# A change to a kernel

A Trainium2 kernel in Tile. Each change is traced through the code before it is run; then its result is given, and at the end why.

## The inputs

From the reference program:

~~~python
D_MODEL = 1024
BATCH = 1
SEQ = 256
DEPTH = 2
N_MIXERS = 2
ROPE_THETA = 500000.0
ROT_DIM = 16
Q_BLOCK = 128
NORM_EPS = 1e-6
NEG_INF = -1e30
DA_HEAD_DIM = 64
DA_V_DIM = 2 * DA_HEAD_DIM
DA_HEADS = D_MODEL // DA_V_DIM
NSA_HEAD_DIM = 64
NSA_HEADS = D_MODEL // NSA_HEAD_DIM
NSA_KV_GROUPS = 2
NSA_HEADS_PER_GROUP = NSA_HEADS // NSA_KV_GROUPS
NSA_CMP_BLOCK = 32
NSA_CMP_STRIDE = 16
NSA_CMP_HIDDEN = 4 * NSA_HEAD_DIM
NSA_SEL_BLOCK = 64
NSA_TOP_N = 16
NSA_WINDOW = 512
NSA_FORCE = 1e4
NSA_IN_DIM = NSA_HEADS * NSA_HEAD_DIM + 6 * NSA_KV_GROUPS * NSA_HEAD_DIM + 3 * NSA_HEADS
MOE_GROUPS = 4
MOE_EXPERTS_PER_GROUP = 8
MOE_EXPERTS = MOE_GROUPS * MOE_EXPERTS_PER_GROUP
MOE_TOP_K = 2
MOE_HIDDEN = D_MODEL // 4
HEAD_DIM = 64
D_MIX = D_MODEL
GROUP_W = D_MIX // 4
N_HEADS_A = GROUP_W // HEAD_DIM
N_HEADS_B = GROUP_W // HEAD_DIM
N_GROUPS_C = 4
N_GROUPS_D = 4
MOBA_BLOCK = 256
MOBA_TOPK = 3
QBLOCK = 128
ROPE_DIM = HEAD_DIM // 4
SGU_CHUNK = 128
D_FF = 2816
def setup_inputs(seed=0):
    out = dict(first_inputs(seed))
    for name, value in second_inputs(seed + 1).items():
        if name != "x":
            out[name + "_2"] = value
    return out
def setup_inputs(seed=0):
    import zlib
    import numpy as np
    out = dict(_drawn_inputs(seed))
    spreads = {}
    factors = {'diff_lambda': 7.032,
     'diff_subln_g': 4.088,
     'nsa_cmp_pos': 27.484,
     'nsa_cmp_b1': 31.457,
     'moe_b_group': 22.791,
     'moe_b_expert': 22.981,
     'b_forget_2': 64.0,
     'sgu_ln_g_2': 8.0,
     'sgu_ln_b_2': 31.315,
     'sgu_b_2': 3.593,
     'conv_b_2': 6.704,
     'pool_scale_2': 3.676}
    for name, (base, spread) in spreads.items():
        noise = np.random.default_rng([zlib.crc32(name.encode()), seed]).standard_normal(out[name].shape)
        drawn = base * np.exp(spread * noise) if base else spread * noise
        out[name] = __import__('jax').numpy.asarray(drawn.astype(out[name].dtype))
    for name, factor in factors.items():
        out[name] = (out[name] * factor).astype(out[name].dtype)
    return out
~~~

## The kernel

This version passes the check below. Parts that the changes do not touch are left out, as marked.

~~~python
import math
from contextlib import ExitStack
import numpy as np
import concourse.bass as bass
import concourse.tile as tile
from concourse import mybir
F32 = mybir.dt.float32
F32R = mybir.dt.float32r
BF16 = mybir.dt.bfloat16
I32 = mybir.dt.int32
U32 = mybir.dt.uint32
AF = mybir.ActivationFunctionType
OP = mybir.AluOpType
AX = mybir.AxisListType
PSUM = bass.MemoryType.PSUM
S = 256
D = 1024
KT = D // 128
# ... lines 19 to 23 left out
DFF = 2816
NE = 32
MAGIC = 12582912.0
RING, T1, T2 = 7, 9, 6
NSPLIT = 2
# ... lines 29 to 37 stand in the diff
                  ("ada_b1", 48), ("nsa_cmp_pos", 32), ("ln1_g_2", 16), ("ln1_b_2", 16), ("ln2_g_2", 16), (None, 256),
                  ("conv_b_2", 88), ("ln2_b_2", 16), ("final_g", 8), ("diff_subln_g", 1), ("nsa_cmp_b1", 4),
                  ("sgu_b_2", 8), (None, 384),
                  ("conv_w_2", 264), ("pool_scale_2", 4)):
    if _name is None:
# ... lines 43 to 47 left out
NS = 4
ND = NE - NS
# ... lines 50 to 54 left out
def _quad(rs, s=0):
    return [(32 * i, 32, r, s) for i, r in enumerate(rs)]
STATIC = [_pair(ND, ND + 1), _pair(ND + 2, ND + 3)]
PASSES = [_quad(range(8, 12)), _quad(range(12, 16)), _quad(range(24, 28)), _heavy(0), _pair(5, 6),
          _quad(range(16, 20)), _pair(3, 4), _heavy(1), _quad(range(20, 24)), [(0, 64, 2, 0), (64, 32, 2, 64), (96, 32, 7, 0)]]
REST = [[_heavy(0, 128), _heavy(1, 128), [(0, 64, 2, 96), (64, 32, 2, 160)]],
        [_pair(3, 4, 64), [(0, 32, 5, 64), (32, 32, 6, 64), (64, 32, 7, 32), (96, 32, 8, 32)],
         _quad(range(9, 13), 32), _quad(range(13, 15), 32)],
        [x for e in range(ND, NE) for x in (_heavy(e, 64), [(0, 64, e, 192)])]]
REST_RANKS = [(0, 3), (3, 15), (ND, NE)]
def shape_constants():
    p = np.arange(128)
    cf = np.zeros((128, C_END), np.float32)
    cf[:, C_ID:C_ID + 128] = np.eye(128)
    cf[:, C_NEG:C_NEG + 128] = np.where(p[None, :] > p[:, None], np.float32(NEG), 0)
    cf[:, C_UINC:C_UINC + 128] = p[:, None] <= p[None, :]
    inv_freq = (np.float32(500000.0) ** (-np.arange(0, 16, 2, dtype=np.float32) / np.float32(16))).astype(np.float32)
    pos = np.arange(S, dtype=np.float32)
    ang = pos[:, None] * inv_freq[None, :]
    cos, sin = np.cos(ang).astype(np.float32), np.sin(ang).astype(np.float32)
# ... lines 75 to 81 stand in the diff
    cf[:, C_KR:C_KR + 32] = np.where(e < NS, -16384 * (1 + e), 31 - e)
    cf[:, C_KC:C_KC + 64] = np.where(q % 32 < NS, -16384 * (1 + q % 32), 31 - q % 32)
    cf[:, C_EC] = p % 32
    cf[:, C_CAP:C_CAP + 32] = CAP
    cf[:, C_M8:C_M8 + 8] = p[:, None] % 8 == np.arange(8)[None, :]
    cf[:, C_G8:C_G8 + 240] = np.arange(240)[None, :] == 112 + p[:, None] // 8
    tq = p[:, None] + np.arange(2)[None, :] * 128
    n = np.arange(16)
    ok = (16 * n[None, None, :] + 31 <= tq[:, :, None]) & (n < 15)
    cf[:, C_CMPN:C_CMPN + 32] = np.where(ok, 0, np.float32(NEG)).reshape(128, 32)
    cf[:, C_CMPM:C_CMPM + 32] = ok.reshape(128, 32)
    cf[:, C_BLK:C_BLK + 8] = (p[:, None] // 16) == np.arange(8)[None, :]
    cf[:, C_LSEL:C_LSEL + 4] = (p[:, None] < 8) & (p[:, None] % 4 == np.arange(4)[None, :])
    t = np.arange(S)
    band = np.zeros((S, 4, S), np.float32)
    for g, win in enumerate(POOL_WINDOWS):
        cnt = np.minimum(t + 1, win).astype(np.float32)
        d = t[None, :] - t[:, None]
        band[:, g] = np.where((d >= 0) & (d < win), 1 / cnt[None, :], 0) - (d == 0)
    b = np.zeros((128, 4, 384), np.float32)
    b[:, :, :256] = band[:128]
    b[:, :, 256:] = band[128:, :, 128:]
    return {"const_f": cf, "const_band": b.reshape(128, 1536)}
def emit(tc, A, out, dbg=None):
# ... lines 106 to 108 left out
    with ctx:
        cons = ctx.enter_context(tc.tile_pool(name="cons", bufs=1))
        wp = ctx.enter_context(tc.tile_pool(name="wp", bufs=RING))
        sp = ctx.enter_context(tc.tile_pool(name="sp", bufs=2))
        hp = ctx.enter_context(tc.tile_pool(name="hp", bufs=8))
        tp = ctx.enter_context(tc.tile_pool(name="tp", bufs=2))
        ps = ctx.enter_context(tc.tile_pool(name="ps", bufs=4, space=PSUM))
        def con(shape, name, dt=F32):
            return cons.tile(shape, dt, name=name, tag=name)
        def heap(shape, name, dt=F32):
            return hp.tile(shape, dt, name=name, tag="heap")
        def tmp(shape, name, dt=F32, bufs=None):
            n = int(np.prod(shape[1:])) * (2 if dt == BF16 else 4)
            if n > 1024:
                assert n <= 2048, (name, n)
                return tp.tile(shape, dt, name=name, tag="t2k", bufs=T2)
            if n > 384:
                return tp.tile(shape, dt, name=name, tag="t1k", bufs=T1)
            return tp.tile(shape, dt, name=name, tag=name, bufs=bufs or 2)
        def bank(shape, name, tag="ps", dt=F32):
            return ps.tile(shape, dt, name=name, tag=tag, bufs=4)
# ... lines 130 to 132 left out
        mm = nc.tensor.matmul
        def copy(o, i, eng=0):
            if eng == 0:
                act(o, i, AF.Copy)
            else:
                dve.tensor_copy(o, i)
        vec = heap([128, N_VEC, 128], "vec")
        pool.memset(vec[:, 0, :], 0.0)
        pool.memset(vec[:, 1:, :], 0.0)
        cf = con([128, C_END], "cf")
        nc.sync.dma_start(cf, A["const_f"])
        xn = heap([128, 2, D], "xn")
        pi = con([128, 2], "posi", I32)
        lam = tmp([128, 4, 64], "lam")
        def vload(name, src, eng=nc.sync):
            r0 = VEC_ROWS[name]
            n = src.shape[0]
            while n:
                t, r = divmod(r0, 128)
                m = min(n, 128 - r)
                eng.dma_start(vec[r:r + m, t, :], src[src.shape[0] - n:src.shape[0] - n + m, :])
# ... lines 154 to 173 left out
        ident = cf[:, C_ID:C_ID + 128]
        identb = con([128, 128], "identb", BF16)
# ... lines 176 to 179 left out
        ustrb = con([128, 128], "ustrb", BF16)
        dve.tensor_sub(ustrb, uinc, ident)
        onesb = con([128, 128], "onesb", BF16)
        dve.memset(onesb, 1.0)
        ones = con([128, 1], "ones")
# ... lines 185 to 205 left out
        for k2 in range(KT // 2):
# ... lines 207 to 212 left out
        def wload(src, shape, name="w"):
# ... lines 214 to 225 left out
        def split(w, shape, n=NSPLIT, eng=(dve,) * 8):
# ... lines 227 to 247 left out
        def proj_nat(hh, hl, W, groups, evac, fill=None, fine=0):
            for c0, n in groups:
                for half in range(2):
                    w = wload(kp(W[512 * half:512 * half + 512, c0:c0 + n]), [128, 4, n])
                    fresh = fine > 0
                    wh, wl = first_split(w, [128, 4, n], fine == 1) if fresh else split(w, [128, 4, n])
                    fine -= 1
                    if half == 0:
                        pt = [bank([128, n], "pn", "acc") for _ in range(2)]
# ... lines 257 to 270 left out
        def proj_T(hh, hl, chunk, evac, take, korder=tuple(range(KT))):
            for j in range(4):
# ... lines 273 to 275 left out
                ps_ = [p[:, 0, :], p[:, 1, :] if j < 3 else bank([128, S], "pT", "acc")]
# ... lines 277 to 300 left out
        def ada(i, v):
            box = []
            def step(c):
# ... lines 304 to 314 left out
                row = tmp([128, 256], "adarow")
# ... lines 316 to 324 left out
        def preload(func, after):
            d = tmp([128, 1], "preload")
            act(d, after, func, scale=0.0, bias=ones)
        def moments(n, place, both=True):
            sums, seen = {}, []
            def add(eng, name, x):
# ... lines 331 to 365 left out
        def rsqrt(x, scale, eps, name="rt"):
            shape = list(x.shape)
# ... lines 368 to 385 left out
        def rows(*cols):
# ... lines 387 to 391 left out
        def affine(o, x, scale, bias, on_dve):
            if on_dve:
                dve.tensor_scalar(o, x, scale, bias, op0=OP.mult, op1=OP.add)
            else:
                act(o, x, AF.Identity, scale=scale, bias=bias)
# ... lines 397 to 430 left out
        def rope_tables():
# ... lines 432 to 441 left out
            c3 = math.floor((2 * math.pi - c1 - c2) * 2 ** 27) / 2 ** 27
# ... lines 443 to 459 left out
        def scores(qT, kz, tag):
            s1 = bank([128, 2, 256], "s1", tag)
            mm(s1, qT[:, 128:256], kz, start=True, stop=False, skip_group_check=True)
            s0 = bank([128, 2, 128], "s0", tag)
# ... lines 464 to 507 left out
        def diff_lambda():
# ... lines 509 to 512 left out
            le = tmp([128, 2], "lame")
# ... lines 514 to 517 left out
        def diff_attention(hh, hl, lamf, gate, fill, before_out):
# ... lines 519 to 540 left out
            def head_scores(h):
                s0, s1 = scores(qT[:, h, :], kz[h // 4][:, h % 4, :, :], "acc")
# ... lines 543 to 566 left out
            prev = None
            for h in range(8):
                cur = head_scores(h)
                if prev is not None:
                    head_out(h - 1, prev)
                prev = cur
# ... lines 573 to 593 left out
        def nsa_attention(hh, hl, gate, fill, before_out):
# ... lines 595 to 597 left out
            KZ = heap([128, 2, 2, S], "nkz")
            tc.keep_in_program_order(pool.memset(KZ, 0.0))
            XK = heap([128, 2, 1024], "ncx")
            X = XK[:, 0].rearrange("p (j m c) -> p j m c", j=2, m=16)
# ... lines 602 to 629 left out
            for j in range(2):
# ... lines 631 to 635 left out
                for g in range(2):
                    for half in range(2):
                        rows = slice(64 * half, 64 * half + 64)
# ... lines 639 to 693 left out
            gv = gt.rearrange("p b g h c -> p b (g h c)")
# ... lines 695 to 703 left out
            for b in range(2):
# ... lines 705 to 709 left out
                dve.tensor_add(sc, p.rearrange("p h g n -> p g h n"),
                               cf[:, None, None, C_CMPN + 16 * b:C_CMPN + 16 * b + 16].to_broadcast(bc))
                mx = tmp([128, 2, 8], "cmx")
                dve.tensor_reduce(mx, sc, axis=AX.X, op=OP.max)
                dve.tensor_sub(sc, sc, mx[:, :, :, None].to_broadcast(bc))
                act(sc, sc, AF.Exp)
                dve.tensor_mul(sc, sc, cf[:, None, None, C_CMPM + 16 * b:C_CMPM + 16 * b + 16].to_broadcast(bc))
                sm = tmp([128, 2, 8], "csm")
                dve.tensor_reduce(sm, sc, axis=AX.X, op=OP.add)
                dve.tensor_scalar(sm, sm, 1e-30, None, op0=OP.max)
                dve.reciprocal(sm, sm)
                dve.tensor_mul(sm, sm, gt[:, b, :, :, 0])
                dve.tensor_mul(sc, sc, sm[:, :, :, None].to_broadcast(bc))
                p2 = bank([128, 2, 128], "pct")
                for g in range(2):
                    nc.tensor.transpose(p2[:, g, :], sc[:, g].rearrange("p h n -> p (h n)"), ident)
                dve.tensor_copy(PcT[:, :, b * 128:(b + 1) * 128], p2)
            oh, ol = hilo(None, [128, 8, S], "no")
            def head_scores(h, g):
                s0, s1 = scores(qT[:, h, :], KZ[:, g], "acc")
                mask(s0, s1)
                p0, p1, r = softmax(s0, s1)
# ... lines 732 to 734 left out
            def pair_out(h, pp):
# ... lines 736 to 752 left out
                act(oh[:, h, :], po, AF.Copy)
                dve.tensor_sub(ol[:, h, :], po, oh[:, h, :])
            for h in range(8):
                pp = [head_scores(h, g) for g in range(2)]
                if h == 7:
                    preload(AF.Sqrt, pp[1][1][:, 1, 0:1])
# ... lines 759 to 769 left out
        def router_loads(i):
            wr[i] = con([128, KT, LG], "wr")
            br_[i] = con([128, LG], "br")
            pool.memset(wr[i], 0.0)
            pool.memset(br_[i], -3e38)
# ... lines 775 to 779 left out
            nc.sync.dma_start(br_[i][:, 8:LG], bass.AP(tensor=be.tensor, offset=be.offset, ap=[[0, 128], [1, 32]]))
        def top8(x, name):
            v = tmp([128, 2, 8], name + "v", bufs=1)
            j = tmp([128, 2, 8], name + "i", U32, bufs=1)
            for b in range(2):
# ... lines 785 to 793 stand in the diff
        def eload(w, name, i, e, eng, **kw):
            kt = 2 if name == "down" else KT
            w = w.rearrange("p (k f) -> p k f", k=kt)
            eng.dma_start(w, A["moe_w_" + name][i, e].rearrange("e (p k) f -> p (e k) f", k=kt), **kw)
            return w
        def static_loads(i):
            ring = slots("w", RING) + slots("heap", 3)
            keys = [(nm, e) for P in STATIC for nm in ("gate", "up") for _, _, e, _ in P]
            keys += [("down", e) for P in STATIC for _, _, e, _ in P]
            return ring, {(nm, r): eload(w, nm, i, slice(r - ND, r - ND + 1), nc.sync)
                          for w, (nm, r) in zip(ring, keys)}
        def router(i):
# ... lines 806 to 808 left out
            for c, v in ((0, a), (1, sh)):
                dve.tensor_mul(B8[:, :, c, :], v[:, :, None].to_broadcast([128, KT, 8]),
                               cf[:, None, C_M8:C_M8 + 8].to_broadcast([128, KT, 8]))
            pa = bank([128, 2, 8], "pa2")
            for k in range(KT):
                mm(pa, cf[:, C_G8 + 112 - 16 * k:C_G8 + 240 - 16 * k], B8[:, k], start=(k == 0), stop=(k == KT - 1))
            as2 = tmp([128, 2, 8], "as2", bufs=1)
            dve.tensor_copy(as2, pa)
            wra = tmp([128, KT, LG], "wra")
            dve.tensor_mul(wra, wr[i], a[:, :, None].to_broadcast([128, KT, LG]))
            pb = bank([128, LG], "plb")
            for k in range(KT):
                mm(pb, sh[:, k:k + 1].to_broadcast([128, 128]), wr[i][:, k, :], start=(k == 0), stop=(k == KT - 1))
            lgb = tmp([128, LG], "lgb", bufs=1)
            dve.tensor_add(lgb, pb, br_[i])
            box = []
            squares = moments(1, lambda: [(box[0][:, :, LG], False)])
            def take(k):
                if not box:
                    box.append(bank([128, 2, LG + 1], "plg"))
                pl = box[0]
                for b in range(2):
                    mm(pl[:, b, 0:LG], XT[:, k, 128 * b:128 * b + 128], wra[:, k, :], start=(k == 0 and b == 0),
                       stop=(k == KT - 1), skip_group_check=True)
                squares(k)
            return as2, lgb, box, take
        def moe(i, gate, prepared):
            as2, lgb, (pl,), _ = prepared
            ring, statics = static_loads(i)
            rt = rstd(pl[:, :, LG], EPS)
            lg = tmp([128, 2, LG], "lg", bufs=1)
            for b in range(2):
                dve.scalar_tensor_tensor(lg[:, b, :], pl[:, b, 0:LG], rt[:, b:b + 1], lgb, op0=OP.mult, op1=OP.add)
            hn = [heap([128, 2, D], f"hn{s}", F32R) for s in "hl"]
            xs = heap([128, 2, D], "xs")
            for b in range(2):
                for c in range(2):
                    p = bank([128, 512], "phn")
                    for q in range(4):
                        nc.tensor.transpose(p[:, q * 128:(q + 1) * 128], XT[:, 4 * c + q, b * 128:(b + 1) * 128], ident)
                    pv = p.rearrange("t (p k) -> t k p", k=KT)
                    hv, lv, xv = (x[:, b, :].rearrange("t (k p) -> t k p", k=KT)[:, :, 64 * c:64 * c + 64]
                                  for x in (*hn, xs))
# ... lines 852 to 876 stand in the diff
            mm(pq[:, 0:32], onesb[0:1, 0:64], keyb[:, 0:32], start=False, stop=True, skip_group_check=True)
            for b in range(2):
                mm(pq[:, 32:33], memb[:, b].rearrange("p c e -> p (c e)"), b32[:, 0:1], start=False, stop=False,
                   skip_group_check=True)
            mm(pq[:, 32:33], keyb[:, 32:96], onesb[0:1, 0:1], start=False, stop=True, skip_group_check=True)
            for b in range(2):
                mm(pq[:, 33:34], memb[:, b].rearrange("p c e -> p (c e)"), onesb[:, 0:1], start=False, stop=(b == 1),
# ... lines 884 to 889 left out
            dve.tensor_reduce(erank, krow, axis=AX.X, op=OP.add)
            Q2 = tmp([64, 64], "Q2", bufs=1)
            dve.tensor_scalar(Q2, cf[0:64, C_IB:C_IB + 64], erank, None, op0=OP.is_equal)
            pid = bank([1, 2, 32], "pid")
            mm(pid[:, 0, :], cf[0:64, C_EC:C_EC + 1], Q2[:, 0:32], start=True, stop=True, skip_group_check=True)
            mm(pid[:, 1, :], kcol[:, 1:2], Q2[:, 0:32], start=False, stop=True, skip_group_check=True)
            ids = tmp([1, 2, 32], "ids", I32, bufs=1)
            dve.tensor_copy(ids, pid)
            short = tmp([1, 32], "short", bufs=1)
            dve.tensor_sub(short, pid[:, 1, :], cf[0:1, C_CAP:C_CAP + 32])
            over = tmp([1, 4], "over", bufs=1)
            for c, (lo, hi) in enumerate([(0, NE)] + REST_RANKS):
                dve.tensor_reduce(over[:, c:c + 1], short[:, lo:hi], axis=AX.X, op=OP.max)
# ... lines 903 to 1011 stand in the diff
                return nc.values_load(ids[0:1, c, r:r + 1], engines=[engine], min_val=0, max_val=(NE - 1, S)[c],
                                      skip_runtime_bounds_check_because="a place in a permutation of the experts, or a"
                                      " number of tokens")
            slot = [0]
            ring_order = []
            def load(nm, r):
                if (nm, r) in statics:
                    return statics[nm, r]
                if slot[0] == 0:
                    new = slots("whi", 2) + slots("wlo", 2)
# ... lines 1022 to 1026 left out
                slot[0] += 1
                SP = mybir.EngineType.SP
                if r >= ND:
                    return eload(w, nm, i, slice(r - ND, r - ND + 1), nc.sync)
                kw = {"cond": reg(1, r, SP) > 0} if r >= COND else {}
                return eload(w, nm, i, bass.ds(reg(0, r, SP), 1), nc.sync, **kw)
# ... lines 1033 to 1046 stand in the diff
                    dve.memset(p, 0.0)
                w = [{r: load(nm, r) for r in experts(blocks)} for nm in ("gate", "up")]
                tiles = [id(x.tensor) for y in w for x in y.values()]
                assert len(set(tiles)) == len(tiles)
                for g in range(2):
                    for k in range(KT):
# ... lines 1053 to 1058 stand in the diff
                yl = tmp([128, 512], "yl", F32R)
                act(yh, p, AF.Copy)
                dve.tensor_sub(yl, p, yh)
                for mq in range(4):
                    m = 4 * dh + mq
                    c = slice(128 * mq, 128 * mq + 128)
                    mm(acc[m // 2][:, m % 2, :], yl[:, c], PT, start=(not started[0] and m % 2 == 0), stop=False,
                       skip_group_check=True)
                    mm(acc[m // 2][:, m % 2, :], yh[:, c], PT, start=False, stop=last, skip_group_check=True)
                started[0] = started[0] or dh == 1
            def hidden_T(a):
                pa = bank([128, 2, 128], "paT")
                for f in range(2):
                    nc.tensor.transpose(pa[:, f, :], a[:, f, :], ident)
# ... lines 1073 to 1075 left out
            def down(P, last):
                blocks, a, PT = P
                if last:
                    preload(AF.Sqrt, a[:, 0, 0:1])
                wd = {r: load("down", r) for r in experts(blocks)}
                aT = hidden_T(a)
                for dh in range(2):
                    p = bank([128, 512], "py")
                    if covered(blocks) < 128:
                        dve.memset(p, 0.0)
                    for f in range(2):
                        for row, M, r, s0 in blocks:
                            mm(p[row:row + M, :], aT[:, f, row:row + M], wd[r][:, f, 512 * dh:512 * dh + 512],
                               start=(f == 0), stop=(f == 1), skip_group_check=True)
                    scatter(p, dh, PT, last)
                    if last:
                        for m in range(4 * dh, 4 * dh + 4):
                            ev(m, acc[m // 2][:, m % 2, :])
# ... lines 1094 to 1100 stand in the diff
                    return eload(rest_w[0], nm, i, e, pool)
                p = bank([128, 2, 256], "pgu")
                if covered(blocks) < 128:
                    dve.memset(p, 0.0)
                for g, nm in enumerate(("gate", "up")):
                    for e in experts(blocks):
                        w = rload(nm, e)
                        for row, M, r, s0 in blocks:
                            for k in range(KT if r == e else 0):
                                mm(p[row:row + M, g, :], hg[:, k, row:row + M], w[:, k, :],
                                   start=(g == 0 and k == 0), stop=(k == KT - 1), skip_group_check=True)
                _, a, PT = glu(P, p)
                aT = hidden_T(a)
                py = [bank([128, 512], "py") for _ in range(2)]
                if covered(blocks) < 128:
                    for p in py:
                        dve.memset(p, 0.0)
                for e in experts(blocks):
                    w = rload("down", e)
                    for row, M, r, s0 in blocks:
                        for dh in range(2 if r == e else 0):
                            for f in range(2):
                                mm(py[dh][row:row + M, :], aT[:, f, row:row + M], w[:, f, 512 * dh:512 * dh + 512],
                                   start=(f == 0), stop=(f == 1), skip_group_check=True)
                for dh in range(2):
                    scatter(py[dh], dh, PT, False)
# ... lines 1127 to 1156 stand in the diff
            return rstd(p, EPS)
        def dump(name):
            if name in dbg:
                nc.sync.dma_start(dbg[name], XT)
        def ln_scale(p):
# ... lines 1162 to 1167 left out
            dve.scalar_tensor_tensor(mu, mu, -1.0, rt, op0=OP.mult, op1=OP.mult)
            return rt, mu
        def layer_norm(p, g, b):
            rt, mu = ln_scale(p)
            r, r1 = rows(rt), rows(mu)
            hh, hl = hilo(None, [128, KT, S], "f")
            for k in range(KT):
# ... lines 1175 to 1178 left out
                affine(x, x, g[:, k:k + 1], b[:, k:k + 1], k % 2)
                pool.tensor_sub(hl[:, k, :], x, hh[:, k, :])
            return hh, hl
        def last_norm():
            p, moment = ln_moments()
            on = heap([128, 2, D], "on")
            gb = heap([128, 2, D], "gb")
            for i, nm in enumerate(("ln2_g_2", "ln2_b_2")):
                bcast(gb[:, i, :], A[nm][DEPTH - 1], D)
            def take(k):
                moment(k)
                t = bank([128, 2, 128], "pon")
                for b in range(2):
                    nc.tensor.transpose(t[:, b, :], XT[:, k, b * 128:(b + 1) * 128], ident)
                copy(on[:, :, 128 * k:128 * k + 128], t, 0)
            def finish():
                rt, mu = ln_scale(p)
                for i in range(4):
                    b, c = i // 2, slice(512 * (i % 2), 512 * (i % 2) + 512)
                    x = on[:, b, c]
                    affine(x, x, rt[:, b:b + 1], mu[:, b:b + 1], False)
# ... lines 1200 to 1203 left out
        def add_scaled(m, p):
            dve.scalar_tensor_tensor(XT[:, m, :], XT[:, m, :], ALPHA, p, op0=OP.mult, op1=OP.add)
# ... lines 1206 to 1208 left out
        def second_small(l):
            bfc, lng, lnb = con([128, 4], "bfc"), con([128, 256], "lng"), con([128, 256], "lnb")
            swT, pwz = con([128, 4, 128], "swT"), con([128, 2, 128], "pwz")
# ... lines 1212 to 1221 left out
            def finish():
                p = bank([128, 4, 128], "psw")
                for g in range(4):
                    nc.tensor.transpose(p[:, g, :], sw[:, g, :], ident)
                dve.tensor_mul(swT, p, uinc[:, None, :].to_broadcast([128, 4, 128]))
            return finish
        def mixer(l, hh, hl, rt=None):
            W = A["w_in_2"][l]
            bfc, lng, lnb, swT, pwz = second[l]
            qk2 = heap([128, 2, 2, 512], "mqk")
            qk, qkb = qk2[:, 0], qk2[:, 1]
            vq = heap([128, 2048], "mvq")
# ... lines 1234 to 1300 left out
            def gating():
                gu = gz[:, :, 0:256]
                v = gz[:, :, 256:512].rearrange("p b (g c) -> p b g c", c=64)
                b4 = [128, 2, 4, 64]
# ... lines 1305 to 1327 left out
                pt = bank([128, 2, S], "ptr")
# ... lines 1329 to 1353 left out
            def pair_scores(j):
                s0, s1 = scores(qT[:, j, :], kz[:, j, :, :], "ps")
# ... lines 1356 to 1382 left out
            prev = pair_scores(0)
# ... lines 1384 to 1389 left out
            for j in range(1, 4):
                cur = pair_scores(j)
                pair_out(j - 1, prev)
                prev = cur
# ... lines 1394 to 1400 left out
        def ffn(l, hh, hl):
# ... lines 1402 to 1412 left out
            def up(j):
                W = []
                for side in range(2):
                    c0 = DFF * side + 256 * j
                    w = wload(kp(Wu[:, c0:c0 + 256]), [128, KT, 256])
                    W.append((first_split(w, [128, KT, 256], side == 1) if j == 0 else split(w, [128, KT, 256])) + (bank([128, 2, S], "pup"),))
                sides = [(k, side) for side in range(2) for k in range(KT)]
                for parts, order in ([(0, 1), sorted(sides)], [(2,), sides]) if j == 0 else ([(0, 1, 2), sides],):
                    for k, side in order:
                        wh, wl, p = W[side]
                        for m in range(2):
                            c = slice(m * 128, m * 128 + 128)
                            mm3(p[:, m, :], wh[:, k, c], wl[:, k, c], hh[:, k, :], hl[:, k, :], k == 0 and m == 0,
                                k == KT - 1, parts)
                u = [[conv(W[side][2][:, m, :], (DFF * side) // 128 + 2 * j + m, f"cv{side}{m}") for m in range(2)]
                     for side in range(2)]
                ah = tmp([128, 2, S], "fah", F32R)
                al = tmp([128, 2, S], "fal", F32R)
                for m in range(2):
                    act(u[0][m], u[0][m], AF.Silu)
                    dve.tensor_mul(u[0][m], u[0][m], u[1][m])
                    act(ah[:, m, :], u[0][m], AF.Copy)
                    dve.tensor_sub(al[:, m, :], u[0][m], ah[:, m, :])
                if j == NJ - 1:
                    preload(AF.Sqrt, al[:, 1, 0:1])
                return ah, al
            def down(j, P, take=None):
                ah, al = P
                w = wload(kp(Wd[256 * j:256 * j + 256, :]), [128, 2, D])
                wh, wl = split(w, [128, 2, D], eng=(pool, dve) if take else (dve, dve))
                ms = (0, 2, 4, 6, 1, 3, 5, 7)
                order = [(f, m) for m in ms for f in range(2)] if take else [(f, m) for f in range(2) for m in range(KT)]
                for f, m in order:
                    c = slice(128 * m, 128 * m + 128)
                    mm3(acc[m // 2][:, m % 2, :], wh[:, f, c], wl[:, f, c], ah[:, f, :], al[:, f, :],
                        j == 0 and f == 0 and m % 2 == 0, bool(take) and f == 1)
                    if take and f == 1:
                        add_scaled(m, acc[m // 2][:, m % 2, :])
                        if m:
                            take(ms[ms.index(m) - 1])
            prev = None
            for j in range(NJ):
                cur = up(j)
                if prev is not None:
                    down(j - 1, prev)
                prev = cur
# ... lines 1459 to 1521 left out
        for k2 in range(KT // 2):
# ... lines 1523 to 1554 left out
~~~

## The check

Each version is built for the chip and then run in the instruction-level simulator with its race detector on. The run must end, and the outputs must be finite and agree with the reference within bounds. A version can fail by a data race, a semaphore race, a deadlock, NaN or inf, wrong values, a read of memory that it has not written, or a refusal by the build. The simulator fills memory that was never written with NaN and refuses most reads of bytes that still belong to an earlier tile. Tile gives a tile its slot at its first write; tiles of one tag take their slots in the order in which the code first writes them, while other ready work may be reordered; a deadlock over slots is found when the kernel is built.

## Change 1, to the kernel above

~~~diff
--- before.py
+++ after.py
@@ -29,9 +29,10 @@
 LG = 40
 TAIL = 9
 COND = 16
+IFAT = 1
 POOL_WINDOWS = (2, 4, 8, 16)
 C_ID, C_NEG, C_UINC, C_CS, C_INVF, C_IOTA, C_CMPN, C_CMPM, C_BLK, C_LSEL, C_IB, C_KR, C_KC, C_EC, C_CAP, C_M8, C_G8, C_END = \
-    np.cumsum([0, 128, 128, 128, 64, 8, 256, 32, 32, 8, 4, 64, 32, 64, 1, 32, 8, 240]).tolist()
+    np.cumsum([0, 128, 128, 128, 64, 8, 257, 32, 32, 8, 4, 64, 32, 64, 1, 32, 8, 240]).tolist()
 VEC_ROWS = {}
 _row = 0
 for _name, _n in (("c", 8), ("ada_b0", 48), ("norm_g", 32), (None, 128),
@@ -75,7 +76,7 @@
     cs = np.stack([np.concatenate([cos, cos], 1), np.concatenate([-sin, sin], 1)], 1)
     cf[:, C_CS:C_CS + 64] = cs.reshape(2, 128, 32).transpose(1, 0, 2).reshape(128, 64)
     cf[:, C_INVF:C_INVF + 8] = inv_freq
-    cf[:, C_IOTA:C_IOTA + 256] = np.arange(256)
+    cf[:, C_IOTA:C_IOTA + 257] = np.arange(257)
     q = np.arange(64)
     cf[:, C_IB:C_IB + 64] = np.where(p[:, None] // 32 == q[None, :] // 32, q[None, :] % 32, -1)
     e = np.arange(32)
@@ -785,9 +786,7 @@
                 dve.max(v[:, b, :], x[:, b, :])
             for b in range(2):
                 dve.max_index(j[:, b, :], v[:, b, :], x[:, b, :])
-            f = tmp([128, 2, 8], name + "f", bufs=1)
-            dve.tensor_copy(f, j)
-            return v, f
+            return v, j
         def slots(tag, n):
             return [{"w": wp, "whi": sp, "wlo": sp, "heap": hp}[tag].tile([128, 2048], F32, name="ew", tag=tag)
                     for _ in range(n)]
@@ -852,25 +851,28 @@
                     act(xv, pv, AF.Copy, scale=rt[:, b:b + 1])
                     act(hv, xv, AF.Copy)
                     pool.tensor_sub(lv, xv, hv)
-            iota = cf[:, C_IOTA:C_IOTA + 256]
-            gv, gf = top8(lg[:, :, 0:8], "tg")
+            iota = cf[:, C_IOTA:C_IOTA + 257]
+            gv, gi = top8(lg[:, :, 0:8], "tg")
             other = tmp([128, 2, 4], "other", bufs=1)
-            for b in range(2):
-                dve.tensor_scalar(other[:, b, :], iota[:, 0:4], gf[:, b, 0:1], -3e38, op0=OP.not_equal, op1=OP.mult)
+            dve.tensor_tensor(other, iota[:, None, 0:4].to_broadcast([128, 2, 4]), gi[:, :, 0:1].to_broadcast([128, 2, 4]),
+                              op=OP.not_equal)
             le = tmp([128, 2, 32], "le", bufs=1)
             b4 = [128, 2, 4, 8]
-            dve.tensor_add(le.rearrange("p b (g e) -> p b g e", e=8),
-                           lg[:, :, 8:LG].rearrange("p b (g e) -> p b g e", e=8),
-                           other[:, :, :, None].to_broadcast(b4))
-            ev_, ef = top8(le, "te")
-            o1 = tmp([128, 2, 32], "o1", bufs=1)
-            memb = tmp([128, 2, 2, 32], "memb", BF16, bufs=1)
-            for b in range(2):
-                dve.tensor_scalar(o1[:, b, :], iota[:, 0:32], ef[:, b, 0:1], None, op0=OP.is_equal)
-            for c in range(2):
-                for b in range(2):
-                    dve.scalar_tensor_tensor(memb[:, b, c, :], iota[:, 0:32], ef[:, b, 1:2], o1[:, b, :],
-                                             op0=OP.is_equal, op1=OP.add)
+            dve.scalar_tensor_tensor(le.rearrange("p b (g e) -> p b g e", e=8), other[:, :, :, None].to_broadcast(b4), -3e38,
+                                     lg[:, :, 8:LG].rearrange("p b (g e) -> p b g e", e=8), op0=OP.mult, op1=OP.add)
+            ev_, ei = top8(le, "te")
+            b4 = [128, 2, 2, 32]
+            o12 = tmp(b4, "o12", bufs=1)
+            dve.tensor_tensor(o12, iota[:, None, None, 0:32].to_broadcast(b4), ei[:, :, 0:2, None].to_broadcast(b4),
+                              op=OP.is_equal)
+            memb = tmp(b4, "memb", BF16, bufs=1)
+            dve.tensor_add(memb, o12[:, :, 0:1, :].to_broadcast(b4), o12[:, :, 1:2, :].to_broadcast(b4))
+            pr = bank([128, 2, 32], "prank")
+            mm(pr[:, 0, :], ustrb, memb[:, 0, 0, :], start=True, stop=True, skip_group_check=True)
+            mm(pr[:, 1, :], onesb, memb[:, 0, 0, :], start=False, stop=False, skip_group_check=True)
+            mm(pr[:, 1, :], ustrb, memb[:, 1, 0, :], start=False, stop=True, skip_group_check=True)
+            rc = tmp(b4, "rc", bufs=1)
+            dve.scalar_tensor_tensor(rc[:, :, 0, :], pr, 1.0, memb[:, :, 0, :], op0=OP.add, op1=OP.mult)
             pq = bank([64, 40], "pcnt")
             for b in range(2):
                 mm(pq[:, 0:32], b32, memb[:, b, 0, :], start=(b == 0), stop=False, skip_group_check=True)
@@ -903,109 +905,114 @@
             overi = tmp([1, 4], "overi", I32, bufs=1)
             dve.tensor_scalar(over, over, 0.0, None, op0=OP.max)
             dve.tensor_copy(overi, over)
-            pr = bank([128, 2, 32], "prank")
-            mm(pr[:, 0, :], ustrb, memb[:, 0, 0, :], start=True, stop=True, skip_group_check=True)
-            mm(pr[:, 1, :], onesb, memb[:, 0, 0, :], start=False, stop=False, skip_group_check=True)
-            mm(pr[:, 1, :], ustrb, memb[:, 1, 0, :], start=False, stop=True, skip_group_check=True)
-            rc = tmp([128, 2, 2, 32], "rc", bufs=1)
-            dve.scalar_tensor_tensor(rc[:, :, 0, :], pr, 1.0, memb[:, :, 0, :], op0=OP.add, op1=OP.mult)
-            dve.tensor_scalar(rc[:, :, 0, :], rc[:, :, 0, :], -1.0, None, op0=OP.add)
             def covered(blocks):
                 return max(row + M for row, M, _, _ in blocks)
-            def one_hot(passes, Pb=None):
-                n = 128 * len(passes)
-                if Pb is None:
-                    Pb = tmp([128, 2, 256], "Pb", BF16)
+            rk = []
+            def one_hot(passes):
+                Pr = tmp([128, 2, 256], "Pr", F32R)
+                Pb = tmp([128, 2, 256], "Pb", BF16) if rk else con([128, 2, 256], "Pbs", BF16)
                 for i, blocks in enumerate(passes):
                     if covered(blocks) < 128:
-                        dve.memset(Pb[:, :, 128 * i + covered(blocks):128 * i + 128], 0.0)
-                    for row, M, r, s0 in blocks:
-                        for b in range(2):
-                            place = rk[:, b, r:r + 1] if Pb is not Pbs else rc[:, b, 0, r - ND:r - ND + 1]
-                            dve.tensor_scalar(Pb[:, b, 128 * i + row:128 * i + row + M], iota[:, s0:s0 + M], place, None,
-                                              op0=OP.is_equal)
-                Pr = tmp([128, 2, 256], "Pr", F32R)
-                act(Pr[:, :, 0:n], Pb[:, :, 0:n], AF.Copy)
+                        dve.memset(Pr[:, :, 128 * i + covered(blocks):128 * i + 128].bitcast(F32), 0.0)
+                    j = 0
+                    while j < len(blocks):
+                        row, M, r, s0 = blocks[j]
+                        n = 1
+                        while j + n < len(blocks) and blocks[j + n][1:] == (M, r + n, s0):
+                            n += 1
+                        place = rk[0][:, :, r:r + n] if rk else rc[:, :, 0, r - ND:r - ND + n]
+                        shape = [128, 2, n, M]
+                        dve.tensor_tensor(Pr[:, :, 128 * i + row:128 * i + row + n * M].rearrange("p b (r m) -> p b r m", m=M),
+                                          iota[:, None, None, 1 + s0:1 + s0 + M].to_broadcast(shape),
+                                          place[:, :, :, None].to_broadcast(shape), op=OP.is_equal)
+                        j += n
+                n = slice(0, 128 * len(passes))
+                act(Pb[:, :, n], Pr[:, :, n], AF.Copy)
                 return passes, Pb, Pr
-            def gather(hot, hg=None):
+            def gather(hot, hg=None, fresh=False):
                 passes, Pb, Pr = hot
                 n = 128 * len(passes)
-                if hg is None:
-                    hg = heap([128, KT, 256], "hg")
+                hg = hg or heap([128, KT, 256], "hg")
+                def place(p, k, part):
+                    for b in range(2):
+                        mm(p[:, k % 2, 0:n], hn[part][:, b, k * 128:(k + 1) * 128], Pr[:, b, 0:n],
+                           start=(b == 0 and part == 0 and k % 2 == 0), stop=(b == 1 and part == 1), skip_group_check=True)
+                ps_ = {}
+                for k2 in range(KT // 2 if fresh else 0):
+                    ps_[k2] = bank([128, 2, 256], "pg")
+                    for kk in range(2):
+                        place(ps_[k2], 2 * k2 + kk, 0)
                 for k2 in range(KT // 2):
-                    p = bank([128, 2, 256], "pg")
-                    for kk in range(2):
-                        k = 2 * k2 + kk
-                        for b in range(2):
-                            for part in range(2):
-                                mm(p[:, kk, 0:n], hn[part][:, b, k * 128:(k + 1) * 128], Pr[:, b, 0:n],
-                                   start=(b == 0 and part == 0), stop=(b == 1 and part == 1), skip_group_check=True)
-                    for kk in range(2):
-                        k = 2 * k2 + kk
-                        affine(hg[:, k, 0:n], p[:, kk, 0:n], as2[:, 0, k:k + 1], as2[:, 1, k:k + 1], kk == 1)
+                    p = ps_[k2] if fresh else bank([128, 2, 256], "pg")
+                    for k in range(2 * k2, 2 * k2 + 2):
+                        for part in range(1 if fresh else 0, 2):
+                            place(p, k, part)
+                    for k in range(2 * k2, 2 * k2 + 2):
+                        affine(hg[:, k, 0:n], p[:, k % 2, 0:n], as2[:, 0, k:k + 1], as2[:, 1, k:k + 1], k % 2 == 1)
                 return passes, Pb, hg
-            def weights(gathered):
+            def weights(i, blocks, Pb):
+                p = bank([128, 2, 128], "pPT", dt=BF16)
+                for b in range(2):
+                    nc.tensor.transpose(p[:, b, :], Pb[:, b, 128 * i:128 * i + 128], identb)
+                t = tmp([128, S], "PT", F32R)
+                act(t, p.rearrange("p b s -> p (b s)"), AF.Copy)
+                p = bank([128, 3], "pcw")
+                if covered(blocks) < 128:
+                    dve.memset(p, 0.0)
+                for b in range(2):
+                    for row, M, r, s0 in blocks:
+                        mm(p[row:row + M, :], Pb[:, b, 128 * i + row:128 * i + row + M], c3[0][:, b, r, :],
+                           start=(b == 0), stop=(b == 1), skip_group_check=True)
+                cws = tmp([128, 1], "cws", bufs=4)
+                dve.tensor_reduce(cws, p, axis=AX.X, op=OP.add)
+                return t, cws
+            def passes_of(gathered):
                 passes, Pb, hg = gathered
                 res = []
                 for i, blocks in enumerate(passes):
-                    rows = slice(128 * i, 128 * i + 128)
-                    p = bank([128, 2, 128], "pPT", dt=BF16)
-                    for b in range(2):
-                        nc.tensor.transpose(p[:, b, :], Pb[:, b, rows], identb)
-                    t = tmp([128, S], "PT", F32R)
-                    act(t, p.rearrange("p b s -> p (b s)"), AF.Copy)
-                    p = bank([128, 3], "pcw")
-                    if covered(blocks) < 128:
-                        dve.memset(p, 0.0)
-                    for b in range(2):
-                        for row, M, r, s0 in blocks:
-                            mm(p[row:row + M, :], Pb[:, b, 128 * i + row:128 * i + row + M], c3[:, b, r, :],
-                               start=(b == 0), stop=(b == 1), skip_group_check=True)
-                    cws = tmp([128, 1], "cws", bufs=4)
-                    dve.tensor_reduce(cws, p, axis=AX.X, op=OP.add)
-                    res.append((blocks, hg[:, :, rows], t, cws))
+                    w = (lambda i=i, blocks=blocks: weights(i, blocks, Pb)) if blocks in STATIC else \
+                        (lambda w=weights(i, blocks, Pb): w)
+                    res.append((blocks, hg[:, :, 128 * i:128 * i + 128], w))
                 return res
-            Pbs = con([128, 2, 256], "Pbs", BF16)
-            P = gather(one_hot(STATIC, Pbs))
-            eg = tmp([128, 2, 8], "eg", bufs=1)
-            dve.tensor_sub(eg, lg[:, :, 0:8], gv[:, :, 0:1].to_broadcast([128, 2, 8]))
-            act(eg, eg, AF.Exp)
-            pt = tmp([128, 2], "ptop", bufs=1)
-            dve.tensor_reduce(pt, eg[:, :, 0:4], axis=AX.X, op=OP.add)
-            dve.reciprocal(pt, pt)
-            e2 = tmp([128, 2], "e2", bufs=1)
-            dve.tensor_sub(e2, ev_[:, :, 1], ev_[:, :, 0])
-            act(e2, e2, AF.Exp)
-            den = tmp([128, 2], "den", bufs=1)
-            dve.tensor_scalar(den, e2, 1.0, None, op0=OP.add)
-            dve.reciprocal(den, den)
-            wt = tmp([128, 2, 2], "wt", bufs=1)
-            dve.tensor_mul(wt[:, 0, :], den, pt)
-            dve.tensor_mul(wt[:, 1, :], wt[:, 0, :], e2)
-            o2 = tmp([128, 2, 32], "o2", bufs=1)
-            dve.tensor_sub(o2, memb[:, :, 0, :], o1)
-            for b in range(2):
-                dve.tensor_scalar(o1[:, b, :], o1[:, b, :], wt[:, 0, b:b + 1], None, op0=OP.mult)
-                dve.scalar_tensor_tensor(rc[:, b, 1, :], o2[:, b, :], wt[:, 1, b:b + 1], o1[:, b, :], op0=OP.mult,
-                                         op1=OP.add)
-            prT = bank([64, 2, 128], "prcT")
-            for b in range(2):
-                nc.tensor.transpose(prT[:, b, :], rc[:, b].rearrange("p c e -> p (c e)"), ident)
-            rcT = tmp([64, 2, 128], "rcT")
-            act(rcT, prT, AF.Copy)
-            prs = bank([128, 2, 2, 32], "prs")
-            for b in range(2):
-                mm(prs[:, b].rearrange("p c e -> p (c e)"), rcT[:, b, :], Q2, start=True, stop=True,
-                   skip_group_check=True)
-            rk = tmp([128, 2, 32], "rk", bufs=1)
-            dve.tensor_copy(rk, prs[:, :, 0, :])
-            c3 = tmp([128, 2, 32, 3], "c3", BF16, bufs=1)
-            rem = tmp([128, 2, 32], "rem", bufs=1)
-            dve.tensor_copy(rem, prs[:, :, 1, :])
-            for c in range(3):
-                dve.tensor_copy(c3[:, :, :, c], rem)
-                if c < 2:
-                    dve.tensor_sub(rem, rem, c3[:, :, :, c])
+            P = passes_of(gather(one_hot(STATIC), fresh=True))
+            c3 = []
+            def ordered():
+                eg = tmp([128, 2, 8], "eg", bufs=1)
+                dve.tensor_sub(eg, lg[:, :, 0:8], gv[:, :, 0:1].to_broadcast([128, 2, 8]))
+                act(eg, eg, AF.Exp)
+                pt = tmp([128, 2], "ptop", bufs=1)
+                dve.tensor_reduce(pt, eg[:, :, 0:4], axis=AX.X, op=OP.add)
+                dve.reciprocal(pt, pt)
+                e2 = tmp([128, 2], "e2", bufs=1)
+                dve.tensor_sub(e2, ev_[:, :, 1], ev_[:, :, 0])
+                act(e2, e2, AF.Exp)
+                den = tmp([128, 2], "den", bufs=1)
+                dve.tensor_scalar(den, e2, 1.0, None, op0=OP.add)
+                dve.reciprocal(den, den)
+                wt = tmp([128, 2, 2], "wt", bufs=1)
+                dve.tensor_mul(wt[:, :, 0], den, pt)
+                dve.tensor_mul(wt[:, :, 1], wt[:, :, 0], e2)
+                preload(AF.Silu, e2[:, 0:1])
+                dve.tensor_mul(o12, o12, wt[:, :, :, None].to_broadcast([128, 2, 2, 32]))
+                dve.tensor_add(rc[:, :, 1, :], o12[:, :, 0, :], o12[:, :, 1, :])
+                prT = bank([64, 2, 128], "prcT")
+                for b in range(2):
+                    nc.tensor.transpose(prT[:, b, :], rc[:, b].rearrange("p c e -> p (c e)"), ident)
+                rcT = tmp([64, 2, 128], "rcT")
+                act(rcT, prT, AF.Copy)
+                prs = bank([128, 2, 2, 32], "prs")
+                for b in range(2):
+                    mm(prs[:, b].rearrange("p c e -> p (c e)"), rcT[:, b, :], Q2, start=True, stop=True,
+                       skip_group_check=True)
+                rk.append(tmp([128, 2, 32], "rk", bufs=1))
+                dve.tensor_copy(rk[0], prs[:, :, 0, :])
+                c3.append(tmp([128, 2, 32, 3], "c3", BF16, bufs=1))
+                rem = tmp([128, 2, 32], "rem", bufs=1)
+                dve.tensor_copy(rem, prs[:, :, 1, :])
+                for c in range(3):
+                    dve.tensor_copy(c3[0][:, :, :, c], rem)
+                    if c < 2:
+                        dve.tensor_sub(rem, rem, c3[0][:, :, :, c])
             acc = [bank([128, 2, S], "acc", "acc") for _ in range(4)]
             started = [False]
             def reg(c, r, engine):
@@ -1033,14 +1040,15 @@
             def experts(blocks):
                 return list(dict.fromkeys(b[2] for b in blocks))
             def glu(P, p):
-                blocks, hg, PT, cws = P
+                blocks, _, weighed = P
+                PT, cws = weighed()
                 sg = tmp([128, 256], "sg")
                 act(sg, p[:, 0, :], AF.Silu)
                 a = tmp([128, 2, 128], "aa")
                 dve.scalar_tensor_tensor(a.rearrange("r f p -> r p f"), sg.rearrange("r (p f) -> r p f", f=2), cws,
                                          p[:, 1, :].rearrange("r (p f) -> r p f", f=2), op0=OP.mult, op1=OP.mult)
                 return blocks, a, PT
-            def up(P):
+            def up(P, between=None):
                 blocks, hg = P[:2]
                 p = bank([128, 2, 256], "pgu")
                 if covered(blocks) < 128:
@@ -1053,6 +1061,8 @@
                         for row, M, r, s0 in blocks:
                             mm(p[row:row + M, g, :], hg[:, k, row:row + M], w[g][r][:, k, :],
                                start=(g == 0 and k == 0), stop=(k == KT - 1), skip_group_check=True)
+                if between:
+                    between()
                 return glu(P, p)
             def scatter(p, dh, PT, last):
                 yh = tmp([128, 512], "yh", F32R)
@@ -1094,7 +1104,7 @@
                         for m in range(4 * dh, 4 * dh + 4):
                             take(m)
             def rest(blocks):
-                P = weights(gather(one_hot([blocks]), rest_hg))[0]
+                P = passes_of(gather(one_hot([blocks]), rest_hg))[0]
                 hg = P[1]
                 def rload(nm, r):
                     e = slice(r - ND, r - ND + 1) if r >= ND else bass.ds(reg(0, r, mybir.EngineType.Pool), 1)
@@ -1127,30 +1137,29 @@
             def flag(c):
                 return nc.values_load(overi[0:1, c:c + 1], min_val=0, max_val=S,
                                       skip_runtime_bounds_check_because="a number of tokens")
-            rest_hg = heap([128, KT, 256], "hg")
-            rest_w = slots("heap", 1)
             for m2 in range(4):
                 mm(acc[m2], identb, ustrb[:, 0:1].to_broadcast([128, 512]), start=True, stop=False,
                    skip_group_check=True)
             started[0] = True
-            with tc.If(flag(0) > 0):
-                for c, group in enumerate(REST):
-                    with tc.If(flag(c + 1) > 0):
-                        for blocks in group:
-                            rest(blocks)
             todo = STATIC + PASSES
-            preload(AF.Silu, ones)
-            P = weights(P)
             prev = None
             for j in range(len(todo)):
                 if len(P) == 1 and j + 1 < len(todo):
                     hot = one_hot(todo[j + 1:j + 3])
-                cur = up(P.pop(0))
+                cur = up(P.pop(0), None if j else ordered)
                 if not P and j + 1 < len(todo):
-                    P = weights(gather(hot))
+                    P = passes_of(gather(hot))
                 if prev is not None:
                     down(prev, False)
                 prev = cur
+                if j == IFAT:
+                    rest_hg = heap([128, KT, 256], "hg")
+                    rest_w = slots("heap", 1)
+                    with tc.If(flag(0) > 0):
+                        for c, group in enumerate(REST):
+                            with tc.If(flag(c + 1) > 0):
+                                for blocks in group:
+                                    rest(blocks)
             ev = add_gated(gate)
             p, take = rms_moments()
             down(prev, True)
~~~

### Trace

**Step 1. The hunks.**
- Constants: `IFAT = 1`; the iota field grows from 256 to 257 columns, so every later `C_` offset moves by one.
- `top8` returns the U32 index tile `j` and no longer an F32 copy.
- Router choice: `other`, `le`, `o12` and `memb` are rebuilt with broadcasts. `pr` (tag "ps") and `rc` move ahead of `pq`, and `rc` keeps rank+1.
- `one_hot` writes `Pr` (F32R, t2k) on DVE, then `Pb` by ACT. `gather` has a `fresh` form with four banks. `weights` handles one pass and is lazy for STATIC.
- `ordered()` holds the combine weights, `rk` and `c3`; it runs inside the first `up`.
- `rest_hg`, `rest_w` (tag heap) and the `tc.If` move to the end of trip j=1.

**Step 2. Do the constants line up?** The sums give C_INVF=448, C_IOTA=456, C_CMPN=713. The fill `cf[:, C_IOTA:C_IOTA + 257] = np.arange(257)` covers 456 to 712. The largest use is `1 + s0:1 + s0 + M` with s0=192, M=64, ending at 257; s0=128 with M=128 also ends at 257. The field holds both.

**Step 3. Rank off by one?** The old rc was (pr+1)*memb-1, with -1 for a non-member, compared with s0+m. Now it is (pr+1)*memb, with 0 for a non-member, compared with 1+s0+m, which is at least 1. `rk` comes from `rc` through the permutation `Q2`, so it too holds rank+1, and every `one_hot` uses the shifted iota. Does anything else read channel 0? `ids` comes from `kcol` and `Q2`, and `c3` from channel 1. No printed reader keeps the old convention.

**Step 4. Integer operands.** `tensor_tensor(other, iota..., gi..., op=OP.not_equal)` mixes F32 and U32 streams. The Trainium skill on VectorE says integer operands are converted and exact below 2^24; these indices are below 32. For a chosen group, `le` = 0*-3e38 + logit; otherwise it is about -3e38, still finite. The same values result as before.
The shape has three free dims (2,4,8), and the same view was a `tensor_add` before. Is it legal for `scalar_tensor_tensor`? Printed uses of that op have at most two free dims, and the Trainium skill does not give its pattern limit. Each operand folds: out to one run of 64, `other` to 8x8, `lg` to 2x32. No printed line shows a refusal; this stays a residual risk.

**Step 5. Membership and weights.** `o12[:, b, c, :]` is 1 where e equals index c. `memb` = o12 slot 0 + slot 1, broadcast over two copies, equal to the old sum. `wt` is now [p, b, c]: `wt[:, :, 0]` = den*pt, `wt[:, :, 1]` = that times e2. `o12 *= wt` then the sum over c gives the old `rc[:, b, 1, :]`. The overwrite of `o12` follows the read for `memb` in program order, and Tile adds the wait. `rc` channel 1 is written before the transposes in `ordered` read it.

**Step 6. one_hot grouping.** For `_quad(range(8,12))`: the first block is (0,32,8,0); the next tails (32,9,0), (32,10,0), (32,11,0) match, so n=4 and columns 0..127 are written as r,m. Block row 32*i matches position i. For `[(0,64,2,0),(64,32,2,64),(96,32,7,0)]`: the tail (32,2,64) differs from (64,3,0), and (32,7,0) from (32,3,64), so there are three separate writes. For rest blocks (5,6 at 64) and (7,8 at 32): two groups of two. `_quad(range(13,15),32)` covers 64 and the memset fills 64..127. `_pair` and `_heavy` are left out; a group is formed only from equal M and s0 with consecutive r, and two equal blocks stacked in rows fit. For STATIC, `rc[:, :, 0, r - ND:r - ND + n]` gives experts 0..3. The ACT copy to `Pb` reads only 128*len(passes) columns, all written. The memset goes through a F32 view of F32R bytes; zeros are exact.

**Step 7. PSUM bits in gather.** The start flag is now `b == 0 and part == 0 and k % 2 == 0`. Fresh, k2=0: k=0 b=0 starts and clears the whole bank; k=0 b=1 adds; k=1 b=0 finds clear bits in columns 256.. and overwrites; b=1 adds. The second loop runs part 1 only, without start, and adds to both halves. The middle k2=1 and last k2=3 behave alike in their own banks. Not fresh: k even part 0 starts, part 1 adds, k odd overwrites clear bits, then adds. The Trainium skill on PSUM allows exactly this: one first_mm and disjoint columns.

**Step 8. Do four fresh banks deadlock?** Tag "ps" has four slots. `pl`, `pr`, `pq` and `pid` all have their last reads written earlier (`lg`, `rc`, `short`), so the four "pg" banks can take the slots. No "ps" tile is written before the affines free ps_[0]. In trip 0, `pgu` stays live while `ordered` takes `prcT` and `prs`, then `pPT` and `pcw`; `prcT` is free after `rcT`. Four suffice.

**Step 9. Who fills rk and c3 before their readers?** Before trip 0, `one_hot(STATIC)` uses `rc`, with `rk` empty, and Pbs. The STATIC `weights` call is a lambda, called in `glu` after `between()` has run `ordered`. At j=1, `len(P) == 1`, so `one_hot(todo[2:4])` reads `rk[0]`, already present; its eager weights read `c3[0]`. The rest passes start after that. Does `blocks in STATIC` catch a wrong pass? PASSES and REST contain no pair of ND.. experts at s0=0, and the lambda captures its own i and blocks.

**Step 10. Heap slots.** Eight slots: static ring 3, `hn` 2, leaving 3 for `xs`, `hg`, and so on. `xs` ends before the gather. At j=1, static `hg` has its last read in `up`; then hg2, `rest_hg` and `rest_w` make three. hg3 comes at j=3, after the If has released the rest tiles. The total is 8, exactly full, with no tile waiting on a later reader.

**Step 11. t1k slots (9).** `o12` (512 B) and `rc` (512 B) land here and are free after `ordered`; `rcT`, PT, `sg` and `aa` fit in trip 0. At j=1: a0, PT0, Pb, a1, PT1, PTp0, PTp1, aT are at most 8. In the If: a1, PT1, PTp0, PTp1 live, plus Pb, PT, sg, aa, aT = 9 even with no release, and Pb is released early. t2k: Pr, yh and yl stay under 6. `cws` has four slots: two pending and one in rest. No cycle appears.

**Step 12. The moved If and acc.** The zeroing `mm(acc[m2], identb, ustrb[:, 0:1]...)` still precedes the loop; column 0 of ustrb is 0, and it sets all bits. `started[0] = True` keeps any scatter from clearing. Static 0's down has accumulated before the If, and rest adds only inside it. Pending `prev` tiles are untouched by `rest`, whose `P` is local. The order of `load` calls on the ring is unchanged, since `rest` uses only `rest_w` on the Pool queue. Lines 1022 to 1026 are left out.

**Step 13. Small items.** `hg = hg or heap(...)` depends on the tile's truth value; a passed `rest_hg` is an ordinary object, and nothing printed makes it false. `preload(AF.Silu, e2[:, 0:1])` reads a finite exp and scales by 0. Space: F32 copies, o1 and o2 go, and cf grows by 4 bytes.

**Step 14. Weighing.** No fault was followed to an end. The riskiest new access is the second-phase accumulation into banks opened by one start, closed by the `k % 2 == 0` condition. Behind it is the delayed read of `c3[0]`, closed by `between()` standing before `glu`. The remaining doubt is a build refusal on the three-dim `scalar_tensor_tensor` or a tight slot count. A pass is forecast.

Verdict before the run: it passes the check (chance of passing: 82 in 100).

### Result

The version deadlocked.

~~~text
DeadlockException: Deadlock detected!
Tile lf_c_16166 (needed by I-16167, InstMemset from kernel.py::1298) is waiting for a slot of tag 'lf_c' (without tag= or offset=, a tile's tag is its name) of pool 'tp' (bufs=1); all of that tag's slots are held by lf_c_12853.
Tile pwz_14053 (needed by I-14054, InstMemset from kernel.py::1222) is waiting for a slot of tag 'pwz' (without tag= or offset=, a tile's tag is its name) of pool 'cons' (bufs=1); all of that tag's slots are held by pwz_1493.
Tile Pb_2361 (needed by I-2351, BassTileConditionalBlock from kernel.py::1158) is waiting for a slot of tag 't1k' of pool 'tp' (bufs=9); only 4 of that tag's slots are held (by PT_2213, PT_2274, PT_2290, aa_2224), but this control-flow block can't start until as many are free as its body uses.
Tile w_6358 (needed by I-6359, InstDMACopy from kernel.py::216) is waiting for a slot of tag 'w' (without tag= or offset=, a tile's tag is its name) of pool 'wp' (bufs=7); all of that tag's slots are held by ew_1908, ew_1909, ew_1910, ew_1911, ew_1912, ew_1913, ew_1914.
Tile bfc_14049 (needed by I-14055, InstDMACopy from kernel.py::1217) is waiting for a slot of tag 'bfc' (without tag= or offset=, a tile's tag is its name) of pool 'cons' (bufs=1); all of that tag's slots are held by bfc_1489.
Tile lng_14050 (needed by I-14056, InstDMACopy from kernel.py::1217) is waiting for a slot of tag 'lng' (without tag= or offset=, a tile's tag is its name) of pool 'cons' (bufs=1); all of that tag's slots are held by lng_1490.
Tile lnb_14051 (needed by I-14057, InstDMACopy from kernel.py::1217) is waiting for a slot of tag 'lnb' (without tag= or offset=, a tile's tag is its name) of pool 'cons' (bufs=1); all of that tag's slots are held by lnb_1491.
If the tiles on a line above must be live at the same time, raise bufs= for their tag or give some of them another tag.
  line 1560, in kernel: with tile.TileContext(nc) as tc:
~~~

## Trying a fix

The third line names the fault: the `tc.If` block cannot start because `t1k` has only 4 of its 9 slots held, by three `PT` and one `aa`, while its body uses more than the 5 left. At the end of trip 1, `prev` holds the second static pass's `PT` and `a`, and the eager `passes_of(gather(hot))` holds two more `PT`; their readers all follow the block. Line `IFAT = 1` sets this off. `cws` (4 slots, 2 pending) is likely the next shortage. The other lines are later tiles queued behind. A repair must leave both tags empty at the block. After trip 0 the remaining static pass is lazy and no `hot` exists, so running `down` first suffices. More buffers would cost space.

~~~diff
--- before.py
+++ after.py
@@ -30,5 +30,5 @@
 TAIL = 9
 COND = 16
-IFAT = 1
+IFAT = 0
 POOL_WINDOWS = (2, 4, 8, 16)
 C_ID, C_NEG, C_UINC, C_CS, C_INVF, C_IOTA, C_CMPN, C_CMPM, C_BLK, C_LSEL, C_IB, C_KR, C_KC, C_EC, C_CAP, C_M8, C_G8, C_END = \
@@ -1154,4 +1154,6 @@
                 prev = cur
                 if j == IFAT:
+                    down(prev, False)
+                    prev = None
                     rest_hg = heap([128, KT, 256], "hg")
                     rest_w = slots("heap", 1)
~~~

With trip 0 flushed, no `t1k`, `t2k`, `cws` or "ps" tile crosses the block, as before the change. Heap holds at most ring 3, `hn` 2 and the static `hg`, leaving two for `rest_hg` and `rest_w`. The first static pass's down weights are already in the ring, so the load order stays. The accumulators are opened before the loop. The remaining risk is a second fault, such as a race or a value error, hidden by the deadlock. Chance of passing: 86 in 100.

The patched version passed the check.

The pass confirms that the flush clears the shortage; it was not run on a chip. The patch cures the fault; in exchange, the second static pass's `up` no longer stands before the block, nor between the first pass's `up` and its `down`. "A repair must leave both tags empty" says more than is shown: the message shows only that five free `t1k` slots are too few, so the demand lies between six and nine, and no run tested `cws`. Moving `IFAT` and the flush were not tested apart.

## Why change 1 failed

The rule that decides the case is in the message: a conditional block "can't start until as many are free as its body uses". The body's own demand is not printed; it must exceed the five slots left over.

The tiles held across the block can only be given back by `down`, which the code writes after it. `down` also writes new `yh` tiles of tag `t2k`, as `rest` does inside the block, and tiles of one tag are first written in code order. So `down` cannot finish ahead of the block. Before the change, the block stood ahead of `P = weights(P)` and of the first `up`, so no pass's `PT` or `aa` was live across it.

On a chip. The build stops while the instructions are being ordered, so no program exists and nothing reaches a chip.

The trace in hindsight. Step 11 went wrong. It named the four live tiles exactly, then added one pass's worth, "plus Pb, PT, sg, aa, aT = 9 even with no release", and took the nine slots as enough. It assumed that the body needs slots for only one `rest` call. `REST` holds 3 + 4 + 8 = 15 passes, each writing at least `Pb`, `PT`, `sg` and `aa` in `t1k`; two passes already write eight such tiles against five free slots. The sum over all passes cannot be the demand, since the patched version builds with nine slots; the message shows only that more than five are asked for. The step's count of `cws`, "two pending and one in rest", rests on the same one-call assumption, though the message does not name that tag.

To carry over. When a control-flow block such as a `tc.If` is placed or moved, list per tag the tiles written before it and last read after it, and compare the free slots with the demand of the whole body, which can be more than one pass's tiles and may reach the tag's full `bufs`.
